# A change to a kernel

A Trainium2 kernel in raw Bass. Each change is traced through the code before it is run; then its result is given, and at the end why.

## The inputs

From the reference program:

~~~python
D_MODEL = 1024
BATCH = 1
SEQ = 256
DEPTH = 1
MEM_LEN = 256
DA_HEADS = 8
DA_HEAD_DIM = 64
DA_QK = DA_HEADS * 2 * DA_HEAD_DIM
DA_V = DA_HEADS * 2 * DA_HEAD_DIM
Q_BLOCK = 128
SSD_EXPAND = 2
SSD_INNER = SSD_EXPAND * D_MODEL
SSD_HEAD_DIM = 64
SSD_HEADS = SSD_INNER // SSD_HEAD_DIM
SSD_GROUPS = 4
SSD_HEADS_PER_GROUP = SSD_HEADS // SSD_GROUPS
SSD_STATE = 128
SSD_CONV = 4
SSD_CHUNK = 128
SSD_CONV_DIM = SSD_INNER + 2 * SSD_GROUPS * SSD_STATE
XA_HEADS = 4
XA_HEAD_DIM = D_MODEL // XA_HEADS
D_FF = 2816
N_BRANCH = 2
IN_SIZES = (DA_QK, DA_QK, DA_V, SSD_INNER, SSD_CONV_DIM, SSD_HEADS, N_BRANCH * D_MODEL)
IN_WIDTH = DA_QK + DA_QK + DA_V + SSD_INNER + SSD_CONV_DIM + SSD_HEADS + N_BRANCH * D_MODEL
NORM_EPS = 1e-6
SUBLN_EPS = 1e-5
HY_WIDTH = 512
HY_ORDER = 2
SHORT_CONV = 3
FILTER_EMB = 33
FILTER_HIDDEN = 64
DECAY_TARGET = 1e-2
FAST_DECAY = 0.3
SLOW_DECAY = 1.5
MIN_DECAY = math.log(DECAY_TARGET) / SLOW_DECAY
MLA_HEADS = 8
QK_NOPE = 64
V_DIM = 64
def setup_inputs(seed=0):
    out = dict(first_inputs(seed))
    for name, value in second_inputs(seed + 1).items():
        if name != "x":
            out[name + "_2"] = value
    return out
def setup_inputs(seed=0):
    import zlib
    import numpy as np
    out = dict(_drawn_inputs(seed))
    spreads = {}
    factors = {'ffn1_pre_g': 3.074,
     'ffn1_post_g': 4.753,
     'mix_post_g': 4.131,
     'b_gate': 8.0,
     'da_lambda_q1': 8.0,
     'da_subln_g': 6.563,
     'ssd_conv_b': 4.035,
     'ssd_norm_g': 5.479,
     'xa_pre_g': 4.973,
     'xa_post_g': 4.904,
     'mem_norm_g': 3.29,
     'ffn2_pre_g': 7.162,
     'ffn2_post_g': 8.0,
     'g_norm_2': 8.0,
     'b_gate_2': 21.402,
     'b_short_2': 8.0,
     'b_f1_2': 8.0,
     'freq_1_2': 8.0,
     'b_f2_2': 8.0,
     'freq_2_2': 8.0,
     'hy_bias_2': 5.097,
     'g_cq_2': 64.0,
     'w_uq_2': 3.772,
     'g_ckv_2': 64.0,
     'g_qn_2': 64.0,
     'g_kn_2': 64.0}
    for name, (base, spread) in spreads.items():
        noise = np.random.default_rng([zlib.crc32(name.encode()), seed]).standard_normal(out[name].shape)
        drawn = base * np.exp(spread * noise) if base else spread * noise
        out[name] = __import__('jax').numpy.asarray(drawn.astype(out[name].dtype))
    for name, factor in factors.items():
        out[name] = (out[name] * factor).astype(out[name].dtype)
    return out
~~~

## The kernel

This version passes the check below. Parts that the changes do not touch are left out, as marked.

~~~python
import math
from contextlib import ExitStack
import numpy as np
import concourse.bass as bass
from concourse import mybir
F32 = mybir.dt.float32
F32R = mybir.dt.float32r
I32 = mybir.dt.int32
ALU = mybir.AluOpType
ACT = mybir.ActivationFunctionType
AX = mybir.AxisListType
P = 128
SEQ = 256
TOK = SEQ // P
D = 1024
KD = D // P
# ... lines 17 to 23 left out
SSD_HEADS = 32
# ... lines 25 to 37 left out
Q_LORA, KV_LORA = 384, 256
# ... lines 39 to 51 left out
W_IN2_AT = {"hy": 0, "z_hy": 1536, "cq": 2048, "ckv": 2432, "rope": 2688, "z_at": 2720, "gate": 3232}
def weight_blocks():
    out = []
    def add(stage, w, cols, kt=KD, row=0):
        out.append((stage, w, row, kt, cols))
# ... lines 57 to 62 left out
    def plain(stage, w, at, n, width=256, kt=KD):
        for i in range(n):
            add(stage, w, [(at + i * width, width)], kt)
    ffn(1)
    plain("xa_kv", "xa_w_kv", 0, 8)
    add("dt", "w_in", [(W_IN_AT["dt"], SSD_HEADS)])
    plain("xbc", "w_in", W_IN_AT["xbc"], 12)
    plain("qkv", "w_in", W_IN_AT["q"], 12)
    plain("z", "w_in", W_IN_AT["z"], 8)
    plain("gate", "w_in", W_IN_AT["gate"], 8)
    plain("ssd_out", "w_branch_ssd", 0, 8, 128, 16)
    plain("attn_out", "w_branch_attn", 0, 4)
    plain("mix_out", "w_mix_out", 0, 4)
    plain("xa_q", "xa_w_q", 0, 4)
    plain("xa_o", "xa_w_o", 0, 4)
    ffn(2)
    add("cq", "w_in_2", [(W_IN2_AT["cq"], 256)])
    add("ckv", "w_in_2", [(W_IN2_AT["ckv"], 256)])
    add("cq_rope", "w_in_2", [(W_IN2_AT["cq"] + 256, P), (W_IN2_AT["rope"], QK_ROPE)])
    plain("z_hy", "w_in_2", W_IN2_AT["z_hy"], 2)
    plain("z_at", "w_in_2", W_IN2_AT["z_at"], 2)
    add("uq", "w_uq_2", [(0, 512)], 3)
    add("uq", "w_uq_2", [(512, 256)], 3)
    add("ukv", "w_ukv_2", [(0, 1024)], 2)
    plain("hy", "w_in_2", W_IN2_AT["hy"], 4)
    plain("gate2", "w_in_2", W_IN2_AT["gate"], 2)
    plain("steps", "w_in_2", W_IN2_AT["hy"] + 4 * 256, 2)
    plain("steps", "w_in_2", W_IN2_AT["gate"] + 2 * 256, 6)
    plain("hy_out", "w_hy_out_2", 0, 2, 512, 4)
    plain("at_out", "w_attn_out_2", 0, 2, 512, 4)
    plain("out", "w_out_2", 0, 4)
    return out
def up_at(n, j):
    return FIRST[f"ffn{n}"] + (j if j < 2 else 2 + 3 * (j // 2 - 1) + 2 * (j % 2))
def down_at(n, c):
    return FIRST[f"ffn{n}"] + (3 * c + 3 if c < PAIRS - 1 else 3 * PAIRS - 1)
def hy_at(i):
    return FIRST["hy"] + i if i < 4 else FIRST["steps"] + i - 4
def gate_at(i):
    return FIRST["gate2"] + i if i < 2 else FIRST["steps"] + i
BLOCKS = weight_blocks()
NBLOCK = len(BLOCKS)
assert NBLOCK % RING == 0
FIRST = {}
for _n, _b in enumerate(BLOCKS):
    FIRST.setdefault(_b[0], _n)
COLS = {}
for _name, _len in [("ffn1_pre_g", 8), ("mix_pre_g", 8), ("xa_pre_g", 8), ("mem_norm_g", 8), ("ffn2_pre_g", 8),
                    ("g_norm_2", 8), ("b_gate", 16), ("da_subln_g", 1), ("ssd_conv_w", 96), ("ssd_conv_b", 24),
                    ("ssd_norm_g", 16), ("b_gate_2", 16), ("w_short_2", 36), ("b_short_2", 12), ("g_cq_2", 3),
                    ("g_ckv_2", 2)]:
    COLS[_name] = (sum(v[1] for v in COLS.values()), _len)
NCOLS = sum(v[1] for v in COLS.values())
ROWS = {}
for _name, _len in [("ssd_dt_bias", 32), ("ssd_A_log", 32), ("ssd_D", 32), ("da_lambda_q1", 64), ("da_lambda_k1", 64),
                    ("da_lambda_q2", 64), ("da_lambda_k2", 64), ("g_qn_2", QK_DIM), ("g_kn_2", QK_DIM)]:
    ROWS[_name] = (sum(v[1] for v in ROWS.values()), _len)
NROWS = sum(v[1] for v in ROWS.values())
X_READY = [3, 6, 9, 12]
POST_SSQ = [4, 9, 14, 18]
# ... lines 123 to 129 stand in the diff
    return ((0,), (1, 2), (3, 4), (5, 6), (7,)) if n in RAW else ((0, 1), (2, 3), (4, 5), (6, 7))
COLUMNS_AT = [sum(len(columns_of(m)) for m in range(1, n)) for n in range(7)]
BY_SCALAR, BY_VECTOR = (0, 2, 4), (1, 3)
FOLD_AT = (0, 1, 1 + P)
FOLD = ((2, 0), (1, 2))
MIXED = [slice(0, 2), slice(2, 4), slice(4, 6), slice(6, 7), slice(7, 8)]
Y_TURNS = [4, 5, 6, 7, 0, 1, 2, 3]
POST = ["ffn1_post_g", "mix_post_g", "xa_post_g", "ffn2_post_g"]
def shape_constants():
    i = np.arange(P)
    upper = (i[:, None] <= i[None, :]).astype(np.float32)
    strict = (i[:, None] > i[None, :]).astype(np.float32)
    causal = np.where(strict.T > 0, np.float32(-1e30), np.float32(0))
    mask = np.concatenate([causal, np.zeros((P, P), np.float32), causal], axis=1)
    square = np.concatenate([np.eye(P, dtype=np.float32), upper, strict, mask], axis=1)
    w = 2 * np.pi * (np.arange(SEQ) + 0.5) / (2 * SEQ)
    s = np.arange(SEQ)
    def tiles(m):
        return np.ascontiguousarray(m.reshape(-1, P, m.shape[1]).transpose(1, 0, 2).astype(np.float32))
    even, odd = s[0::2], s[1::2]
    low = w[0:P]
    ahead = np.concatenate([np.cos(even[:, None] * low), np.cos(odd[:, None] * low),
                            -np.sin(even[:, None] * low), -np.sin(odd[:, None] * low)], axis=1)
    back = np.concatenate([np.cos(low[:, None] * even), np.cos(low[:, None] * odd),
                           -np.sin(low[:, None] * even), -np.sin(low[:, None] * odd)], axis=1) / SEQ
    fold = ahead.copy()
    fold[0, 2 * P:3 * P] = -np.sin(SEQ * low)
    dft = np.concatenate([ahead, fold, back], axis=1).astype(np.float32)
    t = np.linspace(0.0, 1.0, SEQ, dtype=np.float32)[:, None]
    bands = (FILTER_EMB - 1) // 2
    f = np.linspace(1e-4, bands - 1, bands, dtype=np.float32)
    ang = np.float32(2.0 * np.pi / SEQ) * np.arange(SEQ, dtype=np.float32)[:, None] * f[None, :]
    emb = np.concatenate([t, np.cos(ang), -np.sin(ang)], axis=-1).astype(np.float32)
    deltas = np.abs(np.linspace(math.log(1e-2) / 1.5, math.log(1e-2) / 0.3, HY, dtype=np.float32))
    order = np.concatenate([s[-1:], odd, even])
    decay = np.exp(-t * deltas).astype(np.float32)
    decay = np.concatenate([decay[order[at:at + P]] for at in FOLD_AT], axis=1)
    inv = np.float32(10000.0) ** (-np.arange(0, QK_ROPE, 2, dtype=np.float32) / np.float32(QK_ROPE))
    rot = s.astype(np.float32)[:, None] * inv[None, :]
    rope = tiles(np.concatenate([np.cos(rot), np.sin(rot)], axis=1))
    return {"c_square": square, "c_dft": dft, "c_emb": np.ascontiguousarray(emb[order].T), "c_decay": decay, "c_rope": rope}
def program(nc, a, out):
    with ExitStack() as ctx:
        def sb(name, shape, dt=F32, scope=ctx):
            return scope.enter_context(nc.sbuf_tensor("sb_" + name, shape, dt))
        sems = {}
        def S(name):
            if name not in sems:
                sems[name] = ctx.enter_context(nc.semaphore("s_" + name))
            return sems[name]
        strict_r = sb("strict_r", [P, P], F32R)
        rstd = sb("rstd", [P, 16])
        m_ssq = sb("m_ssq", [P, TOK * MLA_HEADS])
        xr = sb("xr", [P, TOK])
        xa_r = sb("xa_r", [P, TOK])
        fcols = sb("fcols", [FILTER_HIDDEN, 4])
        sub_g = sb("sub_g", [P, 1])
        ssq = sb("ssq", [P, TOK])
        post_ssq = sb("post_ssq", [P, TOK, 4])
        post_sum = sb("post_sum", [P, TOK])
# ... lines 190 to 195 left out
        hT_hi = sb("hT_hi", [P, KD, SEQ], F32R)
        hT_lo = sb("hT_lo", [P, KD, SEQ], F32R)
# ... lines 198 to 210 left out
        def place(at, name, shape, dt=F32):
# ... lines 212 to 219 left out
        for n in (1, 2):
            ffn[n] = {
# ... lines 222 to 224 left out
                "hi": place(24 + LINE, f"ffn{n}_hi", [P, 2, SEQ], F32R),
                "lo": place(26 + LINE, f"ffn{n}_lo", [P, 2, SEQ], F32R),
# ... lines 227 to 304 left out
        gate2 = place(0, "gate2", [P, 16, SEQ])
# ... lines 306 to 314 left out
        ckv = place(35, "ckv", [P, TOK, KV_LORA])
# ... lines 316 to 324 left out
        at_lo = place(53, "at_lo", [P, HY_TILES, SEQ], F32R)
        m_p = place(57, "m_p", [P, 2, 2, SEQ])
        k_rope = place(61, "k_rope", [P, TOK, QK_ROPE])
        m_ropeT = place(61.25, "m_ropeT", [P, TOK, QK_ROPE])
        m_st = place(61.5, "m_st", [P, 2, 2])
        m_sum = place(61.5625, "m_sum", [P, TOK, MLA_HEADS])
        m_rec = place(61.625, "m_rec", [P, TOK, MLA_HEADS])
        m_rs = place(61.6875, "m_rs", [P, TOK * MLA_HEADS])
        at_tok = place(48, "at_tok", [P, TOK, 2, V_DIM])
        msq = place(72, "msq", [P, TOK, MLA_HEADS, QK_DIM])
        m_t = place(100, "m_t", [P, 4, TOK, MLA_HEADS, 16])
        mqT = place(62, "mqT", [QK_DIM, 2, MLA_HEADS, SEQ])
        dft_a = place(78, "dft_a", [P, 4, P])
        m_PT = place(82, "m_PT", [P, 2, SEQ])
        hy_re = place(32, "hy_re", [P, 2, HY])
        hy_im = place(100, "hy_im", [P, 2, HY])
        hy_hi = place(84, "hy_hi", [P, HY_TILES, SEQ], F32R)
        hy_lo = place(88, "hy_lo", [P, HY_TILES, SEQ], F32R)
        mg2 = place(92, "mg2", [P, KD, SEQ])
        mq_rows = mq[:].rearrange("p s t h d -> p s t (h d)")
        banks = [ctx.enter_context(nc.psum_tensor(f"bank{i}", [P, 512], F32)) for i in range(8)]
        block_done, w_hi_in, w_lo_in = S("block_done"), S("w_hi_in"), S("w_lo_in")
        w_landed = [S(f"w_landed{i}") for i in range(RING)]
        bank_full = [S(f"bank_full{i}") for i in range(8)]
        bank_read = [S(f"bank_read{i}") for i in range(8)]
        fills = {}
        used = [0] * 8
        filled = [0] * 8
        def full(eng, key, turn=0):
            bank, _, n, b = fills[key]
            if b is None:
                eng.wait_ge(bank_full[bank], n)
            else:
                eng.wait_ge(block_done, b + 1 + TURN * turn)
            return banks[bank]
        def read(ins, key):
            ins.then_inc(bank_read[fills[key][0]], 1)
        def wait_read(eng, key, turn=0):
            eng.wait_ge(bank_read[fills[key][0]], fills[key][1] + turn)
        block = ctx.enter_context(nc.Block())
        @block.tensor
        def _(pe):
            def claim(key, bank, b=None):
                if used[bank]:
                    pe.wait_ge(bank_read[bank], used[bank])
                used[bank] += 1
                if b is None:
                    filled[bank] += 1
                fills[key] = (bank, used[bank], filled[bank], b)
                return banks[bank]
            def claim_turns(keys, bank, b, turn):
                pe.wait_ge(bank_read[bank], used[bank] + turn)
                for i, key in enumerate(keys):
                    used[bank] += 1
                    fills[key] = (bank, used[bank], filled[bank], b + TURN * i)
                return banks[bank]
            def ends(ins, key):
                ins.then_inc(bank_full[fills[key][0]], 1)
            def product(o, a_hi, a_lo, b_hi, b_lo, first, last):
# ... lines 384 to 395 stand in the diff
                        between()
                    c = slice(at + i * P, at + (i + 1) * P)
# ... lines 398 to 403 stand in the diff
            def feature_block(key, b, tiles, a_hi, a_lo, kt=KD, width=256, bank=None, at=0, last=True, ready=None, between=None):
# ... lines 405 to 411 stand in the diff
                    ends(mm, key)
            def token_block(key, b, width, a_hi, a_lo, bank=None, ready=None):
                hi, lo = weights(b, KD, width)
                o = claim(key, b % 3 if bank is None else bank, b)
                for t in range(TOK):
                    c = slice(t * P, (t + 1) * P)
# ... lines 418 to 423 stand in the diff
            def token_pair(keys, b, a_hi, a_lo, ready, at=None):
# ... lines 425 to 432 stand in the diff
                                     k == 0, k == KD - 1)
                    mm.then_inc(block_done, 1)
            def last_block(key, b, a_hi, a_lo, at=None):
                hi, lo = weights(b, KD, 256)
                for t in range(TOK):
                    o = claim(f"{key}.{t}", at[t] if at else 7 if t else b % 3, b if t else None)
                    c = slice(t * P, (t + 1) * P)
                    for k in range(KD):
                        mm = product(o[:, 0:256], a_hi[:, k, c], a_lo[:, k, c], hi[:, k, :], lo[:, k, :], k == 0, k == KD - 1)
                    if t == 0:
                        ends(mm, f"{key}.{t}")
                mm.then_inc(block_done, 1)
            def turn(o, src):
                return pe.transpose(o, src, ident)
            def stay_warm(a, b, times):
                for _ in range(times):
                    pe.matmul(banks[7][:], a, b, start=True, stop=True)
            def raw_turn(n, landed):
                o = [claim(f"norm{n}.{i}", 3 + i) for i in range(5)]
                for t in range(TOK):
                    for i, group in enumerate(columns_of(n)):
                        for j, k in enumerate(group):
                            if k % 4 == 0:
                                landed(t, k // 4)
                            c = j * SEQ + t * P
                            mm = turn(o[i][:, c:c + P], x[:, t, k * P:(k + 1) * P])
                        if t:
                            ends(mm, f"norm{n}.{i}")
            def x_landed(t, half):
                if half == 0:
                    pe.wait_ge(S(f"x_in{t}"), 16)
            def x_added(i_post):
                def landed(t, half):
                    if t or half == 0:
                        pe.wait_ge(S("x_ready"), X_READY[i_post] - 2 + t + t * half)
                return landed
            def root_turn(n):
                pe.wait_ge(S("root"), n)
                o = claim(f"rb{n}", 3)
                for t in range(TOK):
                    mm = turn(o[:, t * P:(t + 1) * P], xr[:, t:t + 1].to_broadcast([P, P]))
                ends(mm, f"rb{n}")
            def norm_turn(n, src, turns, at=(3, 4, 5, 6)):
                pe.wait_ge(S("xn_ready"), 2 * turns)
                for kp in range(KD // 2):
                    o = claim(f"norm{n}.{kp}", at[kp])
                    for kk in range(2):
                        for t in range(TOK):
                            k = 2 * kp + kk
                            mm = turn(o[:, kk * SEQ + t * P:kk * SEQ + (t + 1) * P], src[:, t, k * P:(k + 1) * P])
                    ends(mm, f"norm{n}.{kp}")
            def norm_done(n):
                first = [group[0] for group in columns_of(n)]
                def ready(k):
                    if k in first:
                        wait_read(pe, f"norm{n}.{first.index(k)}")
                return ready
            def first_block():
                ready = norm_done(0)
                o = claim("up1.0", 0, 0)
                w = w_raw[0][:].rearrange("p (k c) -> p k c", k=KD)
                for i in range(2):
                    for k in range(KD):
                        if i == 0:
                            ready(k)
                            if k % (KD // FIRST_PARTS) == 0:
                                part = k // (KD // FIRST_PARTS)
                                pe.wait_ge(w_landed[0] if part == FIRST_PARTS - 1 else S(f"part_landed0.{part}"), 16)
                        mm = pe.matmul(o[:, i * SEQ:(i + 1) * SEQ], w[:, k, i * P:(i + 1) * P], hT[:, k, :],
                                       start=k == 0, stop=k == KD - 1)
                mm.then_inc(block_done, 1)
            def second_ready(k):
                if k == 0:
                    pe.wait_ge(S("x_lo"), 1)
                    pe.wait_ge(S("part_lo"), 1)
                elif k == KD // SECOND_PARTS:
                    pe.wait_ge(S("x_lo"), 2)
                    pe.wait_ge(w_lo_in, 1)
            def ffn_part(n, norm):
                f = ffn[n]
                def up_block(j, turn=None, between=None):
                    b = up_at(n, j)
                    if turn is None:
                        if b == 0:
                            first_block()
                            return
                        ready = second_ready if b == SPLIT_FROM else None if j else norm_done(norm)
                        feature_block(f"up{n}.{j}", b, 2, hT_hi, hT_lo, ready=ready, between=between)
# ... lines 521 to 527 stand in the diff
                    hi, lo = halves(b, 2, D)
                    for k in range(2):
                        pe.wait_ge(S("ffn_lo"), FF_TILES * (n - 1) + 2 * c + 1 + k + 2 * turn)
                        for i in range(4):
                            t, h = slice(i // 2 * P, (i // 2 + 1) * P), slice(i % 2 * 512, (i % 2 + 1) * 512)
                            first, last = c == 0 and k == 0, c == PAIRS - 1 and k == 1
                            if k == 0 or i < 3 or len(parts) == 1:
                                mm = product(o[i][:], f["hi"][:, k, t], f["lo"][:, k, t], hi[:, k, h], lo[:, k, h], first, last)
                            else:
                                for m, (a, w) in enumerate(((f["hi"], hi), (f["hi"], lo), (f["lo"], hi))):
                                    at = 0
                                    for width in parts if all_three or m == 2 else (512,):
                                        cut = slice(i % 2 * 512 + at, i % 2 * 512 + at + width)
                                        mm = pe.matmul(o[i][:, at:at + width], a[:, k, t], w[:, k, cut], start=False, stop=False)
                                        at += width
                            if c == PAIRS - 1 and k == 1 and i < 3:
                                ends(mm, f"down{n}.{i}")
                    mm.then_inc(block_done, 1)
                for j in range(3):
                    up_block(j, between=(lambda: root_turn(n)) if j == 1 else None)
                o = [claim(f"down{n}.{i}", 3 + i, down_at(n, PAIRS - 1) if i == 3 else None) for i in range(4)]
                down_block(0, 0, *LAST_DOWN[n][0])
                up_block(3)
                with pe.Fori(0, PAIR_TURNS) as turn:
                    up_block(4, turn)
                    down_block(1, turn, *LAST_DOWN[n][1])
                    up_block(5, turn)
                up_block(FF_TILES - 2)
                down_block(PAIRS - 2, 0, *LAST_DOWN[n][2])
                up_block(FF_TILES - 1)
                if n == 1:
                    norm_turn(1, mem_xn, 1, (7, 0, 2, 1))
                down_block(PAIRS - 1)
            pe.wait_ge(S("zeros"), 1)
            stay_warm(zeros[:, 0:P], zeros[:], 2)
            pe.wait_ge(S("ident_in"), 16)
            raw_turn(0, x_landed)
            ffn_part(1, 0)
            for i in range(8):
                if i < 4:
                    feature_block(f"kv{i}", FIRST["xa_kv"] + i, 2, mem_hi, mem_lo, ready=None if i else norm_done(1))
                else:
                    token_block(f"kv{i}", FIRST["xa_kv"] + i, 256, mem_hi, mem_lo)
                if i == 4:
                    norm_turn(2, mix_xn, 2)
            hi, lo = weights(FIRST["dt"], KD, SSD_HEADS)
            o, ready = claim("dt", FIRST["dt"] % 3, FIRST["dt"]), norm_done(2)
            for k in range(KD):
                ready(k)
                mm = product(o[0:SSD_HEADS, 0:SEQ], hi[:, k, :], lo[:, k, :], hT_hi[:, k, :], hT_lo[:, k, :],
                             k == 0, k == KD - 1)
            mm.then_inc(block_done, 1)
            def dt_turn():
                wait_read(pe, "dt")
                o = claim("dtT", 5)
                for t in range(TOK):
                    mm = pe.transpose(o[:, t * SSD_HEADS:(t + 1) * SSD_HEADS], ssd_dtF[:, t * P:(t + 1) * P],
                                      ident[0:SSD_HEADS, 0:SSD_HEADS])
                ends(mm, "dtT")
            xbc, qkv, zb, gb = FIRST["xbc"], FIRST["qkv"], FIRST["z"], FIRST["gate"]
# ... lines 588 to 597 left out
            for i in range(12):
                feature_block(f"xbc{i}", xbc + i, 2, hT_hi, hT_lo)
# ... lines 600 to 637 left out
            for i in range(12):
                if i < 8:
                    feature_block(f"qkv{i}", qkv + i, 2, hT_hi, hT_lo)
                else:
                    token_block(f"qkv{i}", qkv + i, 256, hT_hi, hT_lo)
# ... lines 643 to 645 left out
                        wait_read(pe, f"xT{j}")
                if 1 <= i <= 8:
                    ssd_unit(i - 1)
                if 2 <= i <= 9:
                    ssd_diag(i - 2)
            def da_scores(h):
                for j in range(2):
                    o = claim(f"das{h}.{j}", 3 + j)
                    r = slice(j * DA_DIM, (j + 1) * DA_DIM)
                    pe.matmul(o[:, 0:P], da_q[r, h, 0:P], da_k[r, h, 0:P], start=True, stop=True)
                    mm = pe.matmul(o[:, P:P + SEQ], da_q[r, h, P:SEQ], da_k[r, h, :], start=True, stop=True)
                    ends(mm, f"das{h}.{j}")
            def da_turn(h):
                pe.wait_ge(S("da_P"), 2 * h + 2)
                o = claim(f"daT{h}", 5)
                for j in range(3):
                    mm = turn(o[:, j * P:(j + 1) * P], da_P[:, j * P:(j + 1) * P])
                ends(mm, f"daT{h}")
            def da_out(h):
                wait_read(pe, f"daT{h}")
                o = claim(f"dao{h}", 6)
                e = slice(h * P, (h + 1) * P)
                pe.matmul(o[:, 0:P], da_PT[:, 0:P], da_v[:, 0, e], start=True, stop=True)
                pe.matmul(o[:, P:2 * P], da_PT[:, P:2 * P], da_v[:, 0, e], start=True, stop=False)
                ends(pe.matmul(o[:, P:2 * P], da_PT[:, 2 * P:3 * P], da_v[:, 1, e], start=False, stop=True), f"dao{h}")
            def y_turn(kp):
                o = claim(f"yT{kp}", (5, 6, 3, 4, 7, 5, 6, 7)[kp])
                for i in range(2):
                    for t in range(TOK):
                        k = 2 * kp + i
                        mm = turn(o[:, i * SEQ + t * P:i * SEQ + (t + 1) * P], ssd_y[:, t, k * P:(k + 1) * P])
                ends(mm, f"yT{kp}")
            for i in range(16):
                if i < 8:
                    token_block(f"z{i}", zb + i, 256, hT_hi, hT_lo)
                    if i == 0:
                        for j in range(12):
                            wait_read(pe, f"qkv{j}")
                else:
                    feature_block(f"gate{i - 8}", gb + i - 8, 2, hT_hi, hT_lo)
                if i >= 13:
                    if i == 13:
                        pe.wait_ge(S("ssd_yn"), 8)
                    y_turn(i - 9)
                if 2 <= i <= 12 and i % 2 == 0:
                    da_turn(i // 2 - 1)
                if i <= 10 and i % 2 == 0:
                    da_scores(i // 2)
                if 3 <= i <= 13 and i % 2:
                    da_out(i // 2 - 1)
            y_turn(7)
            y_turn(0)
            y_order = [*range(8, 16), *range(8)]
            def ssd_block(i):
                b = FIRST["ssd_out"] + i
                hi, lo = weights(b, 16, P)
                o = claim(f"ssd{i}", b % 3, b)
                for n, k in enumerate(y_order):
                    if i == 0 and n in (2, 4, 6):
                        y_turn(n // 2)
# ... lines 706 to 711 stand in the diff
                ssd_block(i)
                if i in (3, 4):
                    da_out(i + 3)
                if i in (2, 3):
                    da_turn(i + 4)
                if i in (0, 1):
                    da_scores(i + 6)
                if i == 6:
                    pe.wait_ge(S("da_on"), 2)
                    for hp in range(4):
                        o = claim(f"oT{hp}", 3 + hp)
                        for j in range(2):
                            for t in range(TOK):
                                mm = turn(o[:, j * SEQ + t * P:j * SEQ + (t + 1) * P], da_o[:, 2 * hp + j, t, :])
                        ends(mm, f"oT{hp}")
            for hp in range(4):
                wait_read(pe, f"oT{hp}")
            def filter_hidden(i):
                o = claim(f"hid{i}", 7)
                if i == 0:
                    pe.wait_ge(S("filter_in"), 3 * 16)
                    mm = pe.matmul(o[0:FILTER_HIDDEN, 0:SEQ + 1], w_f12[0:FILTER_EMB, 0, :], emb[:, :], start=True, stop=True)
                else:
                    pe.wait_ge(S("hid_sin"), 1)
                    mm = pe.matmul(o[0:FILTER_HIDDEN, 0:SEQ + 1], w_f12[:, 1, :], hid[:, 1, :], start=True, stop=True)
                ends(mm, f"hid{i}")
            def filter_taps(i, bank):
                t, c = divmod(i, 4)
                if i == 0:
                    pe.wait_ge(S("hid_sin"), 2)
                    pe.wait_ge(S("w_f3_in"), 16)
                o = claim(f"taps{i}", bank)
                at = FOLD_AT[FOLD[t][c % 2]]
                ends(pe.matmul(o[:], hid[:, 3, at:at + P], w_f3[:, c * HY:(c + 1) * HY], start=True, stop=True),
                     f"taps{i}")
            def filter_spectrum(n, at):
                if n == 0:
                    pe.wait_ge(S("folded"), 4)
                    pe.wait_ge(S("dft_f_in"), 16)
                for i in range(4):
                    o = claim(f"spec{n}.{i}", at[i])
                    src = kfil[:, i, 2 * n * HY:(2 * n + 1) * HY] if i < 2 else kdif[:, i - 2, n, :]
                    ends(pe.matmul(o[:], dft_f[:, i, :], src, start=True, stop=True), f"spec{n}.{i}")
            for i in range(4):
                b = FIRST["attn_out"] + i
                if i < 3:
                    feature_block(f"attn{i}", b, 2, o_hi, o_lo)
                else:
                    feature_block("attn3.0", b, 1, o_hi, o_lo, last=False)
                    feature_block("attn3.1", b, 1, o_hi, o_lo, bank=6, at=P)
                if i in (0, 2):
                    filter_hidden(i // 2)
            def mixed_ready(k):
                if k % 2 == 0 or k == 7:
                    pe.wait_ge(S("mixed_lo"), k // 2 + 1 + (k == 7))
            token_pair(("mix0", "mix1"), FIRST["mix_out"], mixed_hi, mixed_lo, mixed_ready)
            token_block("mix2", FIRST["mix_out"] + 2, 256, mixed_hi, mixed_lo)
            last_block("mix3", FIRST["mix_out"] + 3, mixed_hi, mixed_lo)
            xq = FIRST["xa_q"]
            for i in range(6):
# ... lines 772 to 801 left out
            for i in range(XA_HEADS):
                feature_block(f"xaq{i}", FIRST["xa_q"] + i, 2, hT_hi, hT_lo, ready=None if i else norm_done(3))
# ... lines 804 to 821 left out
            token_block("xo2", FIRST["xa_o"] + 2, 256, xa_hi, xa_lo)
# ... lines 823 to 828 left out
            token_block("cq0", FIRST["cq"], 256, sec_hi, sec_lo, ready=norm_done(5))
            token_block("ckv", FIRST["ckv"], 256, sec_hi, sec_lo)
            norm_turn(6, sec_xn, 3)
            token_block("cq1", FIRST["cq_rope"], P + QK_ROPE, sec_hi, sec_lo)
            for i in range(4):
                feature_block(f"zz{i}", FIRST["z_hy"] + i, 2, hT_hi, hT_lo, ready=None if i else norm_done(6))
                if i == 2:
                    pe.wait_ge(S("c_ready"), 4)
                    for k in range(5):
                        if k % 2 == 0:
                            o = claim(f"cT{k // 2}", 3 + k // 2)
                        for t in range(TOK):
                            src = cq[:, t, k * P:(k + 1) * P] if k < 3 else ckv[:, t, (k - 3) * P:(k - 2) * P]
# ... lines 842 to 846 left out
            def token_wide(key, b, kt, width, a_hi, a_lo, at):
                hi, lo = weights(b, kt, width)
                for t in range(TOK):
                    for h in range(0, width, 512):
                        n = min(512, width - h)
                        o = claim(f"{key}.{t}.{h}", at[t * (width // 512 or 1) + h // 512], b)
                        for k in range(kt):
                            mm = product(o[:, 0:n], a_hi[:, k, t * P:(t + 1) * P], a_lo[:, k, t * P:(t + 1) * P],
                                         hi[:, k, h:h + n], lo[:, k, h:h + n], k == 0, k == kt - 1)
                mm.then_inc(block_done, 1)
# ... lines 857 to 931 left out
            def wide_out(key, b, hi, lo, at, ready=None, between=None):
                feature_block(f"{key}.0", b, 2, hi, lo, HY_TILES, 512, bank=at[0], last=False, ready=ready)
                if between:
                    between()
                feature_block(f"{key}.1", b, 2, hi, lo, HY_TILES, 512, bank=at[1], at=256)
            for i in range(4):
                feature_block(f"hy{i}", hy_at(i), 2, hT_hi, hT_lo)
            hyena_turn(0)
            feature_block("gg0", gate_at(0), 2, hT_hi, hT_lo)
            head_turn(0)
            hyena_ahead(0, 0)
            feature_block("gg1", gate_at(1), 2, hT_hi, hT_lo)
# ... lines 944 to 946 left out
            for i in range(MLA_HEADS + 2):
                if i < 2:
                    feature_block(f"hy{4 + i}", hy_at(4 + i), 2, hT_hi, hT_lo)
                elif i < 8:
                    feature_block(f"gg{i}", gate_at(i), 2, hT_hi, hT_lo)
# ... lines 952 to 965 left out
                if i >= 8:
                    wide_out(f"hyo{i - 8}", FIRST["hy_out"] + i - 8, hy_hi, hy_lo, ((0, 1), (2, 6))[i - 8],
                             None if i == 9 else hy_ready,
                             between=(lambda: at_turn(3, 7)) if i == 9 else lambda: mla_turn(7))
# ... lines 970 to 984 left out
            token_pair(("out0", "out1"), FIRST["out"], hT_hi, hT_lo, fin_ready, at=(0, 1))
            token_block("out2", FIRST["out"] + 2, 256, hT_hi, hT_lo, bank=2)
            last_block("out3", FIRST["out"] + 3, hT_hi, hT_lo, (6, 7))
        @block.scalar
        def _(act):
            rounded = [SPLIT_FROM]
            def round_block(b, turn=0):
                act.wait_ge(w_landed[b % RING], 16 * (b // RING + 1 + turn))
                if b >= STAGES:
                    act.wait_ge(block_done, b - STAGES + 1 + TURN * turn)
# ... lines 995 to 1014 left out
            def norm_high(n, gain, hi):
                for i, group in enumerate(columns_of(n)):
                    o = full(act, f"norm{n}.{i}")
                    for j, k in enumerate(group):
                        ins = act.activation(hi[:, k, :], o[:, j * SEQ:(j + 1) * SEQ], ACT.Copy, scale=col(gain, k))
# ... lines 1020 to 1024 left out
            def ffn_part(n):
# ... lines 1026 to 1029 left out
                def high(j, turn=0):
                    if j >= 2:
                        act.wait_ge(block_done, down_at(n, j // 2 - 1) + 1 + TURN * turn)
                    wait_read(act, f"up{n}.{j}", turn)
                    act.activation(f["hi"][:, j % 2, :], f["act"][:, j % 2, :], ACT.Copy).then_inc(S("ffn_hi"), 1)
# ... lines 1035 to 1109 left out
            for side, groups in enumerate(((0, 1, 2), (3, 4))):
# ... lines 1111 to 1113 left out
                act.activation(hT_hi[:, k, :], hT[:, k, :], ACT.Copy).then_inc(S("x_hi"), 1)
# ... lines 1115 to 1121 left out
            for i in range(8):
# ... lines 1123 to 1131 left out
                if i == 4:
                    norm_high(2, "mix_pre_g", hT_hi)
# ... lines 1134 to 1219 left out
            def y_columns(k):
                return (hT_hi, hT_lo) if k < 8 else (y2_hi, y2_lo)
# ... lines 1222 to 1313 left out
            norm_high(3, "xa_pre_g", hT_hi)
# ... lines 1315 to 1357 left out
            norm_high(4, "ffn2_pre_g", hT_hi)
# ... lines 1359 to 1376 left out
            o = full(act, "ckv")
            read(token_scale(ckv, two(o)), "ckv")
            after(FIRST["ckv"])
            norm_high(6, "g_norm_2", hT_hi)
# ... lines 1381 to 1384 left out
            for t in range(TOK):
                if t == 0:
                    wait_read(act, "cq0")
                    wait_read(act, "ckv")
# ... lines 1389 to 1394 left out
                act.activation(c_junk[:, 0:KV_LORA], ckv[:, t, :], ACT.Square, accum_out=c_ssq[:, 1, t:t + 1])\
                    .then_inc(S("c_ssq"), 1)
            after(FIRST["cq_rope"])
            for i in range(4):
# ... lines 1399 to 1401 left out
                if i == 2:
                    for k in range(5):
# ... lines 1404 to 1406 left out
                        act.activation(dst, o[:, k % 2 * SEQ:(k % 2 + 1) * SEQ], ACT.Copy, scale=g).then_inc(S("c_hi"), 1)
# ... lines 1408 to 1467 left out
            def gate_rows(i):
                o = full(act, f"gg{i}")
                for c in range(2):
                    ins = act.activation(gate2[:, 2 * i + c, :], o[:, c * SEQ:(c + 1) * SEQ], ACT.Identity,
# ... lines 1472 to 1480 left out
            for i in range(MLA_HEADS + 2):
# ... lines 1482 to 1496 left out
                if i >= 8:
# ... lines 1498 to 1500 left out
                    act.activation(gate2[:, c, :], gate2[:, c, :], ACT.Sigmoid).then_inc(S("gate2"), 1)
# ... lines 1502 to 1513 left out
            for i in range(4):
                act.wait_ge(S("fin"), i + 1)
                act.activation(hT_hi[:, 2 * i:2 * i + 2, :], mg2[:, 2 * i:2 * i + 2, :], ACT.Copy).then_inc(S("fin_hi"), 1)
            after(NBLOCK - 1)
        @block.vector
        def _(dve):
# ... lines 1520 to 1546 left out
            def inverse_root(dst, sums, n, width, eps, eps_tile=None):
                v, h, q = (newton[:, i, 0:n] for i in range(3))
                if eps_tile is None:
                    link(ts(v, sums, 1.0 / width, eps, ALU.mult, ALU.add))
                else:
                    link(stt(v, sums, 1.0 / width, eps_tile, ALU.mult, ALU.add))
# ... lines 1553 to 1577 left out
            def norm_low(n, gain, hi, lo):
                for i, group in enumerate(columns_of(n)):
                    dve.wait_ge(S("norm_hi"), COLUMNS_AT[n] + i + 1)
                    o = banks[fills[f"norm{n}.{i}"][0]]
                    for j, k in enumerate(group):
                        ins = stt(lo[:, k, :], o[:, j * SEQ:(j + 1) * SEQ], col(gain, k), f32(hi[:, k, :]),
                                  ALU.mult, ALU.subtract)
                    read(ins, f"norm{n}.{i}")
            def ffn_part(n):
                f = ffn[n]
                done = FF_TILES * (n - 1)
                def hidden_tile(j, between, behind, turn=0):
                    o = full(dve, f"up{n}.{j}", turn)
# ... lines 1591 to 1594 left out
                    read(tt(f["act"][:, j % 2, :], o[:, SEQ:2 * SEQ], f["gate"][:, j % 2, :], ALU.mult), f"up{n}.{j}")
                    for b in between:
                        low_block(b, turn)
                    dve.wait_ge(S("ffn_hi"), done + j + 1 + 2 * turn)
                    tt(f["lo"][:, j % 2, :], f["act"][:, j % 2, :], f32(f["hi"][:, j % 2, :]), ALU.subtract)\
# ... lines 1600 to 1638 left out
            def residual(i_post, keys, y, last):
                inverse_root(rstd[:, 2:4], post_ssq[:, :, last], 2, D, EPS, post_sum[:])
                for key in keys:
# ... lines 1642 to 1673 left out
            for side in range(2):
                dve.wait_ge(S("x_hi"), side + 1)
                k = slice(4 * side, 4 * side + 4)
                tt(hT_lo[:, k, :], hT[:, k, :], f32(hT_hi[:, k, :]), ALU.subtract).then_inc(S("x_lo"), 1)
# ... lines 1678 to 1686 left out
            norm_low(2, "mix_pre_g", hT_hi, hT_lo)
# ... lines 1688 to 1820 left out
            def y_low(kp):
                dve.wait_ge(S("y_hi"), Y_TURNS.index(kp) + 1)
                o = banks[fills[f"yT{kp}"][0]]
                for i in range(2):
                    k = 2 * kp + i
                    hi, lo = (hT_hi, hT_lo) if k < 8 else (y2_hi, y2_lo)
                    ins = stt(lo[:, k % 8, :], o[:, i * SEQ:(i + 1) * SEQ], col("ssd_norm_g", k), f32(hi[:, k % 8, :]),
# ... lines 1828 to 1866 left out
            for i in range(8):
                o = full(dve, f"ssd{i}")
                g = mix_gate[:, 8 + i, :]
                read(tt(g, o[:, 0:SEQ], g, ALU.mult), f"ssd{i}")
# ... lines 1871 to 1886 left out
            for i in range(8):
                wait_read(dve, f"ssd{i}")
# ... lines 1889 to 1900 left out
            for i, c in enumerate(MIXED):
                key = f"attn{i}" if i < 3 else f"attn3.{i - 3}"
# ... lines 1903 to 1917 left out
            norm_low(3, "xa_pre_g", hT_hi, hT_lo)
# ... lines 1919 to 1979 left out
            norm_low(4, "ffn2_pre_g", hT_hi, hT_lo)
# ... lines 1981 to 1992 left out
            norm_low(6, "g_norm_2", hT_hi, hT_lo)
            low_after(FIRST["ckv"])
# ... lines 1995 to 1997 left out
            for t in range(TOK):
                ts(cq[:, t, :], cq[:, t, :], rstd[:, 4 + t:5 + t], None, ALU.mult).then_inc(S("c_ready"), 1)
                ts(ckv[:, t, :], ckv[:, t, :], rstd[:, 6 + t:7 + t], None, ALU.mult).then_inc(S("c_ready"), 1)
            low_after(FIRST["z_hy"] + 2)
            for k in range(5):
                dve.wait_ge(S("c_hi"), min(2 * (k // 2) + 2, 5))
                o = banks[fills[f"cT{k // 2}"][0]]
                hi, lo, g = (cq_hi[:, k, :], cq_lo[:, k, :], col("g_cq_2", k)) if k < 3 else \
                    (ckv_hi[:, k - 3, :], ckv_lo[:, k - 3, :], col("g_ckv_2", k - 3))
                ins = stt(lo, o[:, k % 2 * SEQ:(k % 2 + 1) * SEQ], g, f32(hi), ALU.mult, ALU.subtract)
# ... lines 2008 to 2122 left out
            def fin_low(i):
                dve.wait_ge(S("fin_hi"), i + 1)
                tt(hT_lo[:, 2 * i:2 * i + 2, :], mg2[:, 2 * i:2 * i + 2, :], f32(hT_hi[:, 2 * i:2 * i + 2, :]), ALU.subtract)\
                    .then_inc(S("fin_lo"), 1)
            def wide_gate(i, first):
                for p in range(2):
# ... lines 2129 to 2131 left out
                    m, g = mg2[:, k:k + 2, :], gate2[:, (0 if first else 8) + k:(0 if first else 8) + k + 2, :]
# ... lines 2133 to 2146 left out
            for i in range(MLA_HEADS + 2):
# ... lines 2148 to 2188 left out
                if i == 8:
                    at_scale(3)
                    dve.wait_ge(S("gate2"), 1)
# ... lines 2192 to 2195 left out
            dve.wait_ge(S("gate2"), 2)
# ... lines 2197 to 2214 left out
        def _(sp):
# ... lines 2216 to 2222 left out
            sp.wait_ge(block_done, 1)
# ... lines 2224 to 2243 left out
def kernel(**inputs):
# ... lines 2245 to 2249 left out
    for n, (_, w, first, kt, columns) in enumerate(BLOCKS):
        rows = given[w][0][first:first + kt * P].reshape(kt, P, -1).transpose(1, 0, 2)
        width = sum(c for _, c in columns)
        part = stream[n, :, 0:kt * width].reshape(P, kt, width)
        at = 0
# ... lines 2255 to 2276 left out
~~~

## The check

Each version is built for the chip and then run in the instruction-level simulator with its race detector on. The run must end, and the outputs must be finite and agree with the reference within bounds. A version can fail by a data race, a semaphore race, a deadlock, NaN or inf, wrong values, a read of memory that it has not written, or a refusal by the build. The simulator fills memory that was never written with NaN and refuses most reads of bytes that still belong to an earlier tile.

## Change 1, to the kernel above

~~~diff
--- before.py
+++ after.py
@@ -123,7 +123,11 @@
 FIRST_PARTS, SECOND_PARTS = 4, 2
 LINE = 64 / 1024
 LAST_DOWN = {1: (((256, 256), False), ((256, 256), True), ((384, 128), False)),
-             2: (((256, 256), True), ((256, 256), True), ((448, 64), False))}
+             2: (((256, 256), True), ((512,), False), ((448, 64), False))}
+MORE = 2
+WIDER = {"kv5": 2, "xbc1": 2, "xbc7": 2, "xbc10": 2, "qkv1": 2, "qkv7": 2, "qkv8": 2, "qkv9": 2, "qkv10": 2,
+         "gate0": 2, "gate2": 2, "gate4": 2, "gate6": 2, "ssd5": 2, "attn3.0": 2, "mix2": 1, "xaq1": 2, "xo2": 1, "up2.5": 2,
+         "ckv": 1, "zz3": 2, "hy4": 2, "gg6": 2, "gg7": 2, "hyo1.0": 2, "out2": 1}
 SPLIT_FROM = 1
 RAW = (0, 3, 4, 5)
 def columns_of(n):
@@ -384,12 +388,19 @@
                 pe.matmul(o, a_hi, b_hi, start=first, stop=False)
                 pe.matmul(o, a_hi, b_lo, start=False, stop=False)
                 return pe.matmul(o, a_lo, b_hi, start=False, stop=last)
+            def first_half(key, o, k, stat_hi, stat_lo, move_hi, move_lo, kt, width=256):
+                more = [MORE if k == 0 and m < WIDER.get(key, 0) else 0 for m in range(2)]
+                def moving(m, n):
+                    return m[:].rearrange("p k c -> p (k c)")[:, k * width:k * width + n]
+                pe.matmul(o[:, 0:width + more[0]], stat_hi, moving(move_hi, width + more[0]), start=k == 0, stop=False)
+                pe.matmul(o[:, 0:width + more[1]], stat_hi, moving(move_lo, width + more[1]), start=False, stop=False)
+                return pe.matmul(o[:, 0:width], stat_lo, moving(move_hi, width), start=False, stop=k == kt - 1)
             def halves(b, kt, width):
                 return [w[b % STAGES][:, 0:kt * width].rearrange("p (k c) -> p k c", k=kt) for w in (w_hi, w_lo)]
             def weights(b, kt, width):
                 pe.wait_ge(w_lo_in, b + 1 - SPLIT_FROM)
                 return halves(b, kt, width)
-            def feature_products(o, b, tiles, a_hi, a_lo, kt=KD, width=256, at=0, ready=None, between=None):
+            def feature_products(o, b, tiles, a_hi, a_lo, kt=KD, width=256, at=0, ready=None, between=None, key=None):
                 hi, lo = halves(b, kt, width)
                 for i in range(tiles):
                     if between and i == 1:
@@ -398,6 +409,9 @@
                     for k in range(kt):
                         if ready and i == 0:
                             ready(k)
+                        if i == 0:
+                            mm = first_half(key, o, k, hi[:, k, c], lo[:, k, c], a_hi, a_lo, kt)
+                            continue
                         mm = product(o[:, i * SEQ:(i + 1) * SEQ], hi[:, k, c], lo[:, k, c],
                                      a_hi[:, k, :], a_lo[:, k, :], k == 0, k == kt - 1)
                 return mm
@@ -405,7 +419,7 @@
                 if b != SPLIT_FROM:
                     pe.wait_ge(w_lo_in, b + 1 - SPLIT_FROM)
                 o = claim(key, b % 3 if bank is None else bank, b if last else None)
-                mm = feature_products(o, b, tiles, a_hi, a_lo, kt, width, at, ready, between)
+                mm = feature_products(o, b, tiles, a_hi, a_lo, kt, width, at, ready, between, key)
                 if last:
                     mm.then_inc(block_done, 1)
                 else:
@@ -418,6 +432,9 @@
                     for k in range(KD):
                         if ready and t == 0:
                             ready(k)
+                        if t == 0:
+                            mm = first_half(key, o, k, a_hi[:, k, c], a_lo[:, k, c], hi, lo, KD, width)
+                            continue
                         mm = product(o[:, t * 256:t * 256 + width], a_hi[:, k, c], a_lo[:, k, c],
                                      hi[:, k, :], lo[:, k, :], k == 0, k == KD - 1)
                 mm.then_inc(block_done, 1)
@@ -425,8 +442,8 @@
                 both = [(weights(b + i, KD, 256), claim(keys[i], at[i] if at else (b + i) % 3, b + i)) for i in range(2)]
                 for k in range(KD):
                     ready(k)
-                    for (hi, lo), o in both:
-                        product(o[:, 0:256], a_hi[:, k, 0:P], a_lo[:, k, 0:P], hi[:, k, :], lo[:, k, :], k == 0, k == KD - 1)
+                    for key, ((hi, lo), o) in zip(keys, both):
+                        first_half(key, o, k, a_hi[:, k, 0:P], a_lo[:, k, 0:P], hi, lo, KD)
                 for (hi, lo), o in both:
                     for k in range(KD):
                         mm = product(o[:, 256:512], a_hi[:, k, P:SEQ], a_lo[:, k, P:SEQ], hi[:, k, :], lo[:, k, :],
@@ -521,7 +538,7 @@
                         return
                     pe.wait_ge(w_lo_in, b + 1 - SPLIT_FROM + TURN * turn)
                     o = claim_turns([f"up{n}.{j + 2 * i}" for i in range(PAIR_TURNS)], b % 3, b, turn)
-                    feature_products(o, b, 2, hT_hi, hT_lo).then_inc(block_done, 1)
+                    feature_products(o, b, 2, hT_hi, hT_lo, key=f"up{n}.{j}").then_inc(block_done, 1)
                 def down_block(c, turn=0, parts=(512,), all_three=False):
                     b = down_at(n, c)
                     pe.wait_ge(w_lo_in, b + 1 - SPLIT_FROM + TURN * turn)
@@ -706,6 +723,9 @@
                     if i == 0 and k % 2 == 0:
                         wait_read(pe, f"yT{k // 2}")
                     c_hi, c_lo = (hT_hi, hT_lo) if k < 8 else (y2_hi, y2_lo)
+                    if n == 0:
+                        first_half(f"ssd{i}", o, 0, hi[:, k, :], lo[:, k, :], c_hi, c_lo, 16)
+                        continue
                     mm = product(o[:, 0:SEQ], hi[:, k, :], lo[:, k, :], c_hi[:, k % 8, :], c_lo[:, k % 8, :], n == 0, n == 15)
                 mm.then_inc(block_done, 1)
             for i in range(8):
~~~

### Trace

**Step 1. The hunks.**
- Constants: `LAST_DOWN[2][1]` becomes `((512,), False)`; `MORE = 2` and the table `WIDER` are new.
- `first_half` is new. It issues three matmuls for tile `k`, and the first one or two may be 2 columns wider when `k == 0`.
- `feature_products` takes `key` and uses `first_half` for `i == 0`. This touches the bank of the key, the weights as stationary and `a_hi`/`a_lo` as moving operand.
- `feature_block` passes `key`.
- `token_block` uses `first_half` for `t == 0`, with the weight slot as moving operand.
- `token_pair` uses `first_half` for its first half, with names from `zip`.
- `up_block` in the loop passes `key=f"up{n}.{j}"`.
- `ssd_block` uses `first_half` for `n == 0`, then `continue`.
- No semaphore, bank number or allocation changes.

**Step 2. `LAST_DOWN`.** `down_block(1, turn, (512,), False)` now has `len(parts) == 1`, so the condition `k == 0 or i < 3 or len(parts) == 1` is always true. All eight groups go through `product`. At c = 1, `first` needs `c == 0`, so it is False; `last` needs `c == PAIRS - 1`, which is false for the loop body, since `down_block(PAIRS - 2, ...)` follows it. The old path for k = 1, i = 3 issued hi·hi, hi·lo and lo·hi in pieces of 256, all with start and stop False. The new path covers the same 512 columns with the same three terms and flags. `mm` is set before `mm.then_inc(block_done, 1)`. The count of increments per turn stays one.

**Step 3. `first_half` without widening.** Take "up1.1", not in `WIDER`: `more = [0, 0]`. The output is `o[:, 0:256]`, and the moving operand is the flattened `[:, k*256 : k*256+256]`, which is `a_hi[:, k, :]`. Start is `k == 0` on the first matmul, and stop is `k == kt - 1` on the third. For k = 0, 3, 7 the slices are 0:256, 768:1024 and 1792:2048 of 2048. That equals `product`. For "cq1", `token_block` passes width 160: k = 7 gives 1120:1280 of 8·160 = 1280, output 0:160. For "hyo0.0" the weights have width 512, but `first_half` is called with the default 256, which is the width of `hy_hi` rows (`[P, HY_TILES, SEQ]`); the stationary slice still comes from `hi[:, k, c]`. Correct in both.

**Step 4. Does the wide write destroy or corrupt columns 256:258?** Take "qkv1", value 2, with i = 0, k = 0. Matmul 1 writes `o[:, 0:258]` with start: bits of the bank are cleared, then 258 columns overwritten. Matmul 2 is 258 wide with start False: it accumulates on all 258, whose bits are set. Matmul 3 is 256 wide. At k = 1 to 7 only 0:256 accumulate. Then i = 1, k = 0 writes `o[:, 256:512]` with start True, so the stray values in 256:258 are overwritten, not added to. That start also clears the bits of 0:256, but this half has had its last matmul and the data stays, as the Trainium skill's PSUM page says of `first_mm`. Matmuls complete in program order, so the order stray write, then real write, holds.

With value 1 ("ckv", "mix2", "xo2", "out2"), only matmul 1 is wide. For t = 1 the output begins at column 256 with start at k == 0. Same result.

**Step 5. Keys whose second half is not written.** "attn3.0" has `tiles` 1 and "ssd5" uses only `o[:, 0:SEQ]`. Columns 256:258 then keep stray finite data. The reader of ssd takes `o[:, 0:SEQ]`; the reader loop of attn3.0 is left out in part, but `MIXED[3]` is `slice(6, 7)`, one tile of 256. Could a later user accumulate onto the stray columns? The printed claims of banks 0–2 begin with start at k == 0, which clears the bank's bits. Two groups open in one bank: attn3.1 goes to bank 6, attn3.0 to `b % 3`, so no clash.

**Step 6. Is anybody still reading the bank when the wide write lands?** `claim` waits `bank_read[bank] >= used[bank]` for the entire bank before the first matmul. `claim_turns` does so with `+ turn` for up2.5. Readers of a normal block start after `block_done`, and attn3.0's after `ends`. In `token_pair` each key's first half lies before its own `then_inc`. The extra columns are inside the 2 KiB bank: 258·4 = 1032 bytes. No bank conflict follows.

**Step 7. The extra moving read: is tile 1, columns 0:2, ready at k = 0?** `ready(0)` covers only the first group; for norms in `RAW` (0, 3, 4, 5) tile 1 belongs to the second group. So a widened key on the feature path whose `ready(0)` does not cover tile 1 would race.
- The feature keys are xbc1, xbc7, xbc10, qkv1, qkv7, gate0/2/4/6, xaq1, zz3, hy4, gg6, gg7, up2.5, attn3.0 and hyo1.0. `xaq1` has `ready=None if i`, with xaq0 having run `norm_done(3)` over all k. zz3 follows zz0 likewise.
- up2.5 follows up2.0, whose ready was `norm_done(4)` if `norm` is 4; that call is in left-out lines.
- hyo1.0 comes at i = 9 with None, after hyo0 passed `hy_ready`.
- ssd5 reads `y2_hi[:, 1, 0:2]`; `y_order` starts at 8 and ssd0 waited for yT4 through yT7 and yT0 through yT3.
- attn3.0 reads `o_hi[:, 1, 0:2]` after attn0 to attn2 consumed every tile.

**Step 8. The token keys.** kv5, qkv8–10, mix2, xo2, ckv and out2 move weights: `weights` waits `w_lo_in >= b`, the entire block, and flat column 258 is below 2048. "ckv" has no `ready`, and its stationary operand keeps its old slice. mix0, mix1, out0 and out1, which have staged readiness, are absent from `WIDER`, and there only the stationary side is staged.

**Step 9. Release of moving data.** Can a writer overtake the extra read? Each wide matmul reads bytes that the same block reads again at k = 1, so any overwrite already waits beyond it. gate6 with y_turn going on: hT tile 1 is needed by gate6 at k = 1 and by gate7, so the hT writer's wait must already be later than both.

**Step 10. Legality and Python.** The moving operand is a 2-D access, partition plus step 1, 258 long, at most 512. 258 is even and both sides have 258 columns. `m[:]` on an AP from `halves` stays 3-D, and (k c) merges since c rows are contiguous there and in the placed tensors. y2_hi's declaration is left out; it is indexed `[:, k % 8, :]`, which suggests rows of 256. In `ssd_block`, n = 0 has k = 8 and passes tile 0, equal to `k % 8`; `kt` 16 gives stop False, as before. `mm` is assigned later at n = 15. In `attn3.0`, `mm` is the return of `first_half`, so `ends(mm, key)` has an instruction. An omitted caller with `key=None` gets 0 from `WIDER.get`.

**Step 11. Weighing.** No fault was met. The riskiest new access is the 258-column read and write on feature keys: its read is closed by an earlier sibling having passed `norm_done` over every tile, and its write by the second half's `start=k == 0` on `o[:, 256:512]`. Remaining doubt lies in left-out declarations of `y2_hi` and `o_hi`, and in the unstopped stray columns of ssd5 and attn3.0. The forecast is that the version passes.

Verdict before the run: it passes the check (chance of passing: 92 in 100).

### Result

The version passed the check. It also gave the right result on a Trainium2 chip.

## Why change 1 passed

A near version failed with a data race:

~~~text
RaceCondition: Single-core race (core 0)
READ(sb_hy_lo) without proper synchronization with prior op WRITE(sb_hy_lo) which is DVE instruction #1077, but this READ is only synchronized with DVE instructions through #1076.
Prior Instruction I-10762 : DVE TensorTensor wait:S[s_hy_hi]>=2 out=[dt.float32r@sb_hy_lo_set+256:[[1024, 128], [1, 256]]] in=[dt.float32@sb_hyF_set+256:[[3072, 128], [1, 256]], dt.float32@sb_hy_hi_set+256:[[1024, 128], [1, 256]]] op=AluOpType.subtract  update:S[s_hy_lo]++1
[cut]
~~~

From that version to this one:

~~~diff
--- before.py
+++ after.py
@@ -128,5 +128,5 @@
 WIDER = {"kv5": 2, "xbc1": 2, "xbc7": 2, "xbc10": 2, "qkv1": 2, "qkv7": 2, "qkv8": 2, "qkv9": 2, "qkv10": 2,
          "gate0": 2, "gate2": 2, "gate4": 2, "gate6": 2, "ssd5": 2, "attn3.0": 2, "mix2": 1, "xaq1": 2, "xo2": 1, "up2.5": 2,
-         "ckv": 1, "zz3": 2, "hy4": 2, "gg6": 2, "gg7": 2, "hyo0.0": 2, "hyo1.0": 2, "out2": 1}
+         "ckv": 1, "zz3": 2, "hy4": 2, "gg6": 2, "gg7": 2, "hyo1.0": 2, "out2": 1}
 SPLIT_FROM = 1
 RAW = (0, 3, 4, 5)
~~~

`first_half` widens the k = 0 moving read by `MORE = 2` columns. With `width=256`, the flattened slice 0:258 takes two columns of tile 1 before `ready(1)` has run, so a block whose moving operand arrives tile by tile must stay out of `WIDER` unless a wait before its k = 0 matmuls already covers tile 1. That rule comes from the code and the message.

The near version listed `"hyo0.0": 2`, the block called with `hy_ready` (its body is not printed). DVE I-10762 writes `sb_hy_lo` from element 256, 256 long, which is tile 1. The read was synchronized only through DVE #1076, one short of #1077. The message cuts off the reader; likely it is the second matmul of `hyo0.0`, `moving(move_lo, width + more[1])`.

This version drops that key. `hyo1.0` stays, but `None if i == 9 else hy_ready` shows it follows the whole of hyo0, which passed `hy_ready` for every tile. `xaq1` and `zz3` likewise follow siblings that ran `norm_done`.

On the write side, columns 256:258 are overwritten by the second half's k = 0 matmul with start set; the Trainium skill's PSUM page says that such a matmul clears the bits and overwrites. In `ssd5` and `attn3.0` those columns stay stray; ssd's printed reader takes `o[:, 0:SEQ]`.

The trace in hindsight. The forecast was right. Step 7 decided it: it asked whether tile 1's columns 0:2 are ready at k = 0 and stated that a widened feature key whose `ready(0)` does not cover tile 1 would race, which is what the near version's message likely shows. Step 4 closed the PSUM side. Two sentences are too broad, without effect on the verdict. Step 5 says that the printed claims of banks 0–2 begin with start at k == 0, but `norm_turn(1, mem_xn, 1, (7, 0, 2, 1))` claims banks 0, 2 and 1 with transposes. Step 11 credits `norm_done` for every widened feature read, but `attn3.0` and `hyo1.0` read `o_hi` and `hy_hi`, which are covered without `norm_done`: `o_hi` by the `wait_read` of oT0 to oT3 before attn0, `hy_hi` by `hy_ready` in hyo0. Steps 5, 7 and 10 rested partly on left-out lines: attn3.0's reader, the `norm` argument of `ffn_part` for up2.5, `hy_ready`, and the declarations of `y2_hi` and `o_hi`. The simulator pass settles these doubts for the check; the correct result on the chip shows one good run there.

To carry over. When a matmul's moving slice is widened past its tile, check that the wait before it covers the next tile too, and that the extra PSUM columns are either restarted or never read.
